# Hybrid block of attention, gated convolution and gated feed-forward with modulated norms

A Trainium2 kernel in Tile, and a series of changes to it. Each change is traced through the code, then its result is given.

The kernel keeps 512 tokens as 16 tiles of 128 features and multiplies in float32r, each operand split into a high and a low part so that `mm3` adds three products in PSUM. Small matrix-vector products for the modulation run as `fillers` between the projections, on VectorE or on GpSimd with ScalarE, while SyncE issues the loads. Queries, keys, convolution groups 0 to 6 and context keys and values share eight PSUM banks in `psA`; attention then runs in 16 units of 256 queries each, followed by the output projection and a feed-forward over 44 hidden tiles. Dependencies tracked per tile keep reads and writes of the same bytes in the order of the code, and a rotating slot passes to its next tile only after the earlier tile's accesses are done.

## The inputs

The reference program's inputs, by name, type and shape:

~~~text
x: float32 [1, 512, 2048]
c: float32 [1, 2048]
ctx: float32 [1, 256, 2048]
c_ctx: float32 [2048]
w_ada: float32 [1, 2048, 12288]
b_ada: float32 [1, 12288]
norm1_w: float32 [1, 2048]
w_in: float32 [1, 2048, 4608]
q_norm_w: float32 [1, 128]
k_norm_w: float32 [1, 128]
conv_w: float32 [1, 3, 1024]
attn_out_norm_w: float32 [1, 1024]
conv_out_norm_w: float32 [1, 1024]
w_o: float32 [1, 2048, 2048]
norm2_w: float32 [1, 2048]
w_ffn_up: float32 [1, 2048, 11264]
ffn_conv_w: float32 [1, 3, 11264]
w_ffn_down: float32 [1, 5632, 2048]
final_norm_w: float32 [2048]
~~~

## The kernel

This version passes the check below.

~~~python
import math
from contextlib import ExitStack
import numpy as np
import concourse.bass as bass
import concourse.tile as tile
from concourse import mybir
from concourse._compat import with_exitstack
F32 = mybir.dt.float32
F32R = mybir.dt.float32r
AF = mybir.ActivationFunctionType
ALU = mybir.AluOpType
MUL, ADD, SUB, POW = ALU.mult, ALU.add, ALU.subtract, ALU.pow
P = 128
D = 2048
KT = D // P
T = 512
NT = T // P
C = 256
S = T + C
H = 8
HKV = 2
GRID_W = 64
DFF = 5632
FT = DFF // P
CH = 4
EPS = 1e-6
THETA = 10000.0
COLS = [
    ("b_ada", 96), ("norm1_w", 16), ("norm2_w", 16), ("final_norm_w", 16),
    ("q_norm_w", 1), ("k_norm_w", 1), ("attn_out_norm_w", 8), ("conv_out_norm_w", 8),
    ("conv_w", 24), ("ffn_conv_w", 264),
]
COFF = {}
_o = 0
for _n, _w in COLS:
    COFF[_n] = _o
    _o += _w
NCOL = _o
def r(ap):
    return ap.bitcast(F32R)
@with_exitstack
def tile_hybrid_block(ctx: ExitStack, tc: tile.TileContext, a: dict, out: bass.AP):
    nc = tc.nc
    pe, act, dve, pool, sp = nc.tensor, nc.scalar, nc.vector, nc.gpsimd, nc.sync
    PS = bass.MemoryType.PSUM
    cp = ctx.enter_context(tc.tile_pool(name="cp", bufs=1))
    sm = ctx.enter_context(tc.tile_pool(name="sm", bufs=4))
    wp = ctx.enter_context(tc.tile_pool(name="wp", bufs=3))
    hx = ctx.enter_context(tc.tile_pool(name="hx", bufs=40))
    tp = ctx.enter_context(tc.tile_pool(name="tp", bufs=7))
    dp = ctx.enter_context(tc.tile_pool(name="dp", bufs=1, space=bass.MemoryType.DRAM))
    def big(name):
        return hx.tile([P, T], F32, tag="hx", name=name)
    def tmp(name, n=T):
        return tp.tile([P, T], F32, tag="t", name=name)[:, :n]
    cols = cp.tile([P, NCOL], F32, name="cols")
    sp.dma_start(out=cols, in_=a["cols"])
    ident = cp.tile([P, P], F32, name="ident")
    sp.dma_start(out=ident, in_=a["ident"])
    def col(name, i):
        o = COFF[name] + i
        return cols[:, o:o + 1]
    ones = cp.tile([P, P], F32, name="ones")
    dve.memset(ones, 1.0)
    half = cp.tile([P, 8], F32, name="half")
    dve.memset(half, -0.5)
    sel = cp.tile([P, H, H], F32, name="sel")
    dve.memset(sel, 0.0)
    for h in range(H):
        dve.memset(sel[:, h, h:h + 1], 1.0)
    mod = cp.tile([P, 96], F32, name="mod")
    modc = cp.tile([P, 32], F32, name="modc")
    sil = cp.tile([P, D], F32, name="sil")
    rstd_c = cp.tile([P, T], F32, name="rstd_c")
    accs = cp.tile([P, T], F32, name="accs")
    kraw = [cp.tile([P, T], F32, name=f"kraw{i}") for i in range(HKV)]
    cacc, rcx = rstd_c[:, :C], rstd_c[:, C:]
    acca, rstd_a = kraw
    xp = dp.tile([P, KT, T], F32, name="xp")
    yd = dp.tile([P, 8, T], F32, name="yd")
    warm = sm.tile([P, 8], F32, tag="warm", name="warm", bufs=1)
    pool.tensor_tensor(out=warm, in0=ones[:, :8], in1=half, op=POW)
    def split_w(wr, n, eng=None):
        wh = wp.tile([P, 1024], F32, tag="wh", name="wh")
        wl = wp.tile([P, 1024], F32, tag="wl", name="wl")
        act.copy(r(wh[:, :n]), wr[:, :n])
        (eng or dve).tensor_tensor(out=r(wl[:, :n]), in0=wr[:, :n], in1=wh[:, :n], op=SUB)
        return wh, wl
    behind = [None]
    def fetch_w(dst, src):
        behind[0] = sp.dma_start(out=dst, in_=src).ins.name
    def fetch(dst, src):
        i = sp.dma_start(out=dst, in_=src).ins
        if behind[0] is not None:
            tc.add_manual_dep(i, behind[0], mybir.DependencyInfo(
                mybir.DependencyClass.NoSync, mybir.DependencyReason.DATA), reason="pace")
    def load_w(src, n, eng=None):
        wr = wp.tile([P, 1024], F32, tag="wr", name="wr", bufs=4)
        fetch_w(wr[:, :n], src)
        return split_w(wr, n, eng)
    def mm3(ps, wh, wl, xh, xl, start, stop):
        pe.matmul(ps, r(wh), r(xh), start=start, stop=False)
        pe.matmul(ps, r(wh), r(xl), start=False, stop=False)
        pe.matmul(ps, r(wl), r(xh), start=False, stop=stop)
    def matvec(src, s, dst, tile_, eng=None, add=None):
        acc = sm.tile([P, 2], F32, tag="acc", name="acc")
        for i in range(2):
            wr = tile_()
            fetch(wr, src[:, 1024 * i:1024 * (i + 1)])
            si = s[:, i * 1024:(i + 1) * 1024]
            if eng is None:
                dve.tensor_tensor_reduce(out=wr, in0=wr, in1=si, op0=MUL, op1=ADD,
                                         scale=1.0, scalar=0.0, accum_out=acc[:, i:i + 1])
            else:
                eng.tensor_tensor(out=wr, in0=wr, in1=si, op=MUL)
                act.activation(wr, wr, AF.Identity, accum_out=acc[:, i:i + 1])
        if add is None:
            dve.tensor_tensor(out=dst, in0=acc[:, 0:1], in1=acc[:, 1:2], op=ADD)
        else:
            dve.scalar_tensor_tensor(out=dst, in0=acc[:, 0:1], scalar=acc[:, 1:2], in1=add,
                                     op0=ADD, op1=ADD)
    def ada(j, s, dst, tile_, eng=None):
        matvec(a["w_ada"][j], s, dst, tile_, eng, col("b_ada", j))
    def scale1(dst, w):
        dve.tensor_scalar(out=dst, in0=dst, scalar1=1.0, scalar2=w, op0=ADD, op1=MUL)
    def rstd_cols(src, n, width):
        v = sm.tile([P, 16], F32, tag="rv", name="rv")[:, :n]
        dve.tensor_scalar(out=v, in0=src, scalar1=1.0 / width, scalar2=EPS, op0=MUL, op1=ADD)
        q = sm.tile([P, 16], F32, tag="rq", name="rq")[:, :n]
        for i in range(0, n, 8):
            e = min(i + 8, n)
            pool.tensor_tensor(out=q[:, i:e], in0=v[:, i:e], in1=half[:, :e - i], op=POW)
        return q
    def spread(q, nt, psb):
        dg = tmp("dg", nt * P)
        for t in range(nt):
            dve.tensor_scalar(out=dg[:, t * P:(t + 1) * P], in0=ident, scalar1=q[:, t:t + 1],
                              scalar2=None, op0=MUL)
        pe.matmul(psb, ones, dg, start=True, stop=True)
    def rstd_bcast(acc, nt, width, psum, dst):
        ps = psum("st")
        for t in range(nt):
            pe.matmul(ps[:, 2 * t:2 * t + 2], acc[:, t * P:(t + 1) * P], ones[:, :2],
                      start=True, stop=True)
        q = rstd_cols(ps[:, 0:2 * nt:2], nt, width)
        spread(q, nt, ps[:, :nt * P])
        act.copy(dst, ps[:, :nt * P])
    def shift_split(t, bias, hi, lo):
        act.activation(r(hi), t, AF.Identity, bias=bias)
        dve.scalar_tensor_tensor(out=r(lo), in0=t, scalar=bias, in1=hi, op0=ADD, op1=SUB)
    def conv3(dst, src, w, w0, w1, w2):
        act.activation(dst, src, AF.Identity, scale=w1)
        n = w
        dve.scalar_tensor_tensor(out=dst[:, 1:n], in0=src[:, :n - 1], scalar=w0,
                                 in1=dst[:, 1:n], op0=MUL, op1=ADD)
        dve.scalar_tensor_tensor(out=dst[:, :n - 1], in0=src[:, 1:n], scalar=w2,
                                 in1=dst[:, :n - 1], op0=MUL, op1=ADD)
    def add_square(acc, src, first, n=T, eng=None):
        if first:
            act.activation(acc, src, AF.Square)
        else:
            s = tmp("sq", n)
            act.activation(s, src, AF.Square)
            (eng or pool).tensor_tensor(out=acc, in0=acc, in1=s, op=ADD)
    arx = ctx.enter_context(ExitStack())
    arp = arx.enter_context(tc.tile_pool(name="arp", bufs=3, side="right"))
    def ar_tile():
        return arp.tile([P, 1024], F32, tag="ar", name="ar")
    def wr_tile():
        return wp.tile([P, 1024], F32, tag="wr", name="wr", bufs=4)
    psx = ctx.enter_context(ExitStack())
    psA = psx.enter_context(tc.tile_pool(name="psA", bufs=8, space=PS, reuse_waits="tile"))
    def psum(name):
        return psA.tile([P, T], F32, tag="ps", name=name)
    def load_silu(dst, src):
        rows = [wr_tile() for _ in range(2)]
        for i in range(2):
            sp.dma_start(out=rows[i][0:1, :],
                         in_=src[i * 1024:(i + 1) * 1024].rearrange("(o k) -> o k", o=1))
        for j in range(4):
            ps = psum("cb")
            pe.matmul(ps, ones[0:1, :], rows[j // 2][0:1, (j % 2) * T:(j % 2 + 1) * T],
                      start=True, stop=True)
            act.activation(dst[:, j * T:(j + 1) * T], ps, AF.Silu)
    hh = [big(f"hh{k}") for k in range(KT)]
    hl = [big(f"hl{k}") for k in range(KT)]
    qraw = [None] * H
    NQ = 7
    with tc.tile_pool(name="xpl", bufs=16) as xpl:
        load_silu(sil, a["c"])
        xt = []
        acc, rx = kraw[1], rstd_c
        def sh1(k):
            ada(k, sil, mod[:, k:k + 1], ar_tile)
        g0 = [psum(f"g0_{i}") for i in range(NQ)]
        for k in range(KT):
            x = xpl.tile([P, T], F32, tag="x", name="x")
            fetch(x, a["x"][:, k])
            xt.append(x)
            sc = mod[:, 16 + k:17 + k]
            ada(16 + k, sil, sc, ar_tile)
            scale1(sc, col("norm1_w", k))
            act.activation(r(hh[k]), x, AF.Identity, scale=sc)
            dve.scalar_tensor_tensor(out=r(hl[k]), in0=x, scalar=sc, in1=hh[k], op0=MUL, op1=SUB)
            wh, wl = load_w(a["w_g0"][k], NQ * P, pool)
            add_square(acc, x, k == 0, eng=dve)
            for i in range(NQ):
                sl = slice(i * P, (i + 1) * P)
                mm3(g0[i], wh[:, sl], wl[:, sl], hh[k], hl[k], k == 0, k == KT - 1)
        sh1(0)
        rstd_bcast(acc, NT, D, psum, rx)
        for i in range(NQ):
            qraw[i] = big(f"q{i}")
            dve.tensor_tensor(out=qraw[i], in0=g0[i], in1=rx, op=MUL)
        g0 = [psum(f"g1_{i}") for i in range(7)]
        for k in range(KT):
            if k + 1 < KT:
                sh1(k + 1)
            t = tmp("hm")
            dve.scalar_tensor_tensor(out=t, in0=xt[k], scalar=mod[:, 16 + k:17 + k], in1=rx,
                                     op0=MUL, op1=MUL)
            shift_split(t, mod[:, k:k + 1], hh[k], hl[k])
            wh, wl = load_w(a["w_g1"][k], 7 * P, pool)
            for i in range(7):
                sl = slice(i * P, (i + 1) * P)
                mm3(g0[i], wh[:, sl], wl[:, sl], hh[k], hl[k], k == 0, k == KT - 1)
    ab = ctx.enter_context(ExitStack())
    kvp = ab.enter_context(tc.tile_pool(name="kvp", bufs=1, reuse_waits="tile"))
    cs = kvp.tile([P, T], F32, name="cs")
    sn = kvp.tile([P, T], F32, name="sn")
    Kh = [kvp.tile([P, S], F32, name=f"Kh{i}") for i in range(HKV)]
    Kl = [kvp.tile([P, S], F32, name=f"Kl{i}") for i in range(HKV)]
    Vh = kvp.tile([P, S // P, HKV * P], F32, name="Vh")
    Vl = kvp.tile([P, S // P, HKV * P], F32, name="Vl")
    qs = kvp.tile([P, NT, H], F32, name="qs")
    qsn = kvp.tile([P, NT, H], F32, name="qsn")
    qb = kvp.tile([P, H], F32, name="qb")
    with tc.tile_pool(name="scp", bufs=1, reuse_waits="tile") as scp:
        silc = scp.tile([P, D], F32, tag="row", name="silc")
        qacc = scp.tile([P, 2, H], F32, tag="qacc", name="qacc")
        shb = {}
        def shift_row(i):
            shb[i] = scp.tile([P, 2 * T], F32, tag="shb", name="shb")
            for j in range(2):
                ps = psum("shb")
                o = 8 * i + 4 * j
                spread(mod[:, o:o + 4], 4, ps)
                act.copy(shb[i][:, j * T:(j + 1) * T], ps)
        def shift_dot(i, h):
            wr = ar_tile()
            fetch(wr, a["w_qt"][h, :, 1024 * i:1024 * (i + 1)])
            dve.tensor_tensor_reduce(out=wr, in0=wr, in1=shb[i], op0=MUL, op1=ADD, scale=1.0,
                                     scalar=0.0, accum_out=qacc[:, i, h:h + 1])
        fillers = []
        def fill(n):
            for _ in range(n):
                if fillers:
                    fillers.pop(0)()
        def ctx_stat(k):
            x = tmp("cx", C)
            sp.dma_start(out=x, in_=a["ctx"][:, k])
            add_square(cacc, x, k == 0, C)
        def ada_c(j):
            ada(j, silc, modc[:, j:j + 1], ar_tile, pool if j % 3 == 2 else None)
            if j >= 16:
                scale1(modc[:, j:j + 1], col("norm1_w", j - 16))
        load_silu(silc, a["c_ctx"])
        shift_row(0)
        dots = [lambda i=i, h=h: shift_dot(i, h) for i in range(2) for h in range(NQ)]
        dots.insert(NQ, lambda: shift_row(1))
        dots.append(lambda: dve.tensor_tensor(out=qb[:, :NQ], in0=qacc[:, 0, :NQ],
                                                in1=qacc[:, 1, :NQ], op=ADD))
        cq = []
        for j in range(32):
            cq.append(lambda j=j: ada_c(j))
            if j % 2:
                cq.append(lambda j=j: ctx_stat(j // 2))
        while dots:
            fillers += [dots.pop(0), cq.pop(0)]
        fillers += cq
        for j in range(32, 38):
            fillers.append(lambda j=j: ada(j, sil, mod[:, j:j + 1], ar_tile, pool if j % 2 else None))
        def conv_group(g, pb, pc, ph):
            c = tmp("cc")
            act.copy(c, pc)
            dve.tensor_tensor(out=c, in0=c, in1=ph, op=MUL)
            u = tmp("cu")
            conv3(u, c, T, col("conv_w", g), col("conv_w", 8 + g), col("conv_w", 16 + g))
            dve.tensor_tensor(out=u, in0=u, in1=pb, op=MUL)
            add_square(accs, u, g == 0)
            if g < 7:
                sp.dma_start(out=yd[:, g], in_=u)
            return u
        def project(m, ps=None):
            ps = psum("pj") if ps is None else ps
            for hf in range(2):
                wh, wl = load_w(a["w_in"][m, :, hf * 1024:(hf + 1) * 1024], 1024)
                for kk in range(8):
                    k = hf * 8 + kk
                    sl = slice(kk * P, (kk + 1) * P)
                    mm3(ps, wh[:, sl], wl[:, sl], hh[k], hl[k], k == 0, k == KT - 1)
            return ps
        def tables(w):
            sp.dma_start(out=cs, in_=a["cos"])
            sp.dma_start(out=sn, in_=a["sin"])
            act.activation(cs, cs, AF.Identity, scale=w)
            act.activation(sn, sn, AF.Identity, scale=w)
        def rope(src, dst, eng):
            t2 = tmp("r2")
            for qd in range(4):
                i0, o0 = qd * 32, (qd ^ 1) * 32
                eng.tensor_tensor(out=t2[o0:o0 + 32, :], in0=src[i0:i0 + 32, :],
                                  in1=sn[i0:i0 + 32, :], op=MUL)
            eng.tensor_tensor(out=dst, in0=src, in1=cs, op=MUL)
            eng.tensor_tensor(out=dst, in0=dst, in1=t2, op=ADD)
        def head_rows(sqs, n):
            ps = psum("hr")
            nh = len(sqs)
            for i, s in enumerate(sqs):
                pe.matmul(ps[:nh, :n], sel[:, i, :nh], s, start=i == 0, stop=i == nh - 1)
            rows = tmp("rows", n)
            act.copy(rows[:nh], ps[:nh, :n])
            pt = psum("ht")
            for t in range(n // P):
                pe.transpose(pt[:, t * nh:(t + 1) * nh], rows[:nh, t * P:(t + 1) * P],
                             ident[:nh, :nh])
            return pt
        kst = []
        def k_evac(i, ps):
            act.copy(kraw[i], ps)
            s = tmp("ksq")
            act.activation(s, ps, AF.Square)
            kst.append(s)
        def q_finish(h):
            if h >= H:
                return
            q = tmp("qf")
            if h < NQ:
                act.activation(q, qraw[h], AF.Identity, bias=qb[:, h:h + 1])
            else:
                act.copy(q, qraw[h])
            s = tmp("qsq")
            act.activation(s, q, AF.Square)
            rope(q, qraw[h], pool)
            pe.matmul(hr[:H, :], sel[:, h, :], s, start=h == 0, stop=h == H - 1)
        def k_finish():
            tables(col("k_norm_w", 0))
            pt = head_rows(kst, T)
            q = rstd_cols(pt[:, :8], 8, P)
            for i in range(HKV):
                t = tmp("kr")
                rope(kraw[i], t, pool)
                psb = psum("kb")
                spread(q[:, i:8:2], NT, psb)
                dve.tensor_tensor(out=t, in0=t, in1=psb, op=MUL)
                act.copy(r(Kh[i][:, :T]), t)
                dve.tensor_tensor(out=r(Kl[i][:, :T]), in0=t, in1=Kh[i][:, :T], op=SUB)
        k_evac(0, g0[6])
        ps = project(9)
        conv_group(0, g0[0], g0[1], g0[2])
        fill(4)
        k_evac(1, ps)
        ps = project(7)
        conv_group(1, g0[3], g0[4], g0[5])
        fill(4)
        qraw[7] = big("q7")
        act.copy(qraw[7], ps)
        k_finish()
        todo = list(range(H))
        def triplet(g, n):
            ps = []
            for i, m in enumerate((20, 28, 12)):
                ps.append(project(m + g))
                if 4 <= g < 7 and todo:
                    q_finish(todo.pop(0))
                fill(n)
            conv_group(g, ps[2], ps[0], ps[1])
        triplet(2, 4)
        triplet(3, 4)
        tables(col("q_norm_w", 0))
        hr = psum("qr")
        for g in range(4, 7):
            triplet(g, 4)
        while len(fillers) > 6:
            fill(1)
        rstd_bcast(cacc, C // P, D, psum, rcx)
        pv = [psum(f"v{t}") for t in range(NT // 2)]
        pck, pcv = psum("ck"), psum("cv")
        def half_bank(ps, i):
            return ps[:, i * 256:(i + 1) * 256]
        def mm3_half(ps, i, wh, wl, xh, xl, k):
            o = half_bank(ps, i)
            first, last = k == 0 and i == 0, k == KT - 1 and i == 1
            pe.matmul(o, r(wh), r(xh), start=first, stop=False, skip_group_check=True)
            pe.matmul(o, r(wh), r(xl), start=False, stop=False, skip_group_check=True)
            pe.matmul(o, r(wl), r(xh), start=False, stop=last, skip_group_check=True)
        def v_chunk(ch):
            wh, wl = load_w(a["w_v"][:, ch * 1024:(ch + 1) * 1024], 1024)
            for kk in range(4):
                k = ch * 4 + kk
                sl = slice(kk * 256, (kk + 1) * 256)
                for t in range(NT):
                    ts = slice(t * P, (t + 1) * P)
                    mm3_half(pv[t // 2], t % 2, hh[k][:, ts], hl[k][:, ts], wh[:, sl], wl[:, sl], k)
        def v_evac(t, ps):
            act.copy(r(Vh[:, t, :]), ps)
            dve.tensor_tensor(out=r(Vl[:, t, :]), in0=ps, in1=Vh[:, t, :], op=SUB)
        def ctx_kv(k2):
            wh, wl = load_w(a["w_kv"][k2], 1024)
            for kk in range(2):
                k = k2 * 2 + kk
                x = tmp("cx", C)
                sp.dma_start(out=x, in_=a["ctx"][:, k])
                dve.scalar_tensor_tensor(out=x, in0=x, scalar=modc[:, 16 + k:17 + k], in1=rcx,
                                         op0=MUL, op1=MUL)
                hc = tmp("hc")
                hi, lo = hc[:, :C], hc[:, C:]
                shift_split(x, modc[:, k:k + 1], hi, lo)
                for i in range(HKV):
                    sl = slice(kk * 512 + i * P, kk * 512 + (i + 1) * P)
                    mm3_half(pck, i, wh[:, sl], wl[:, sl], hi, lo, k)
                sl = slice(kk * 512 + 256, kk * 512 + 512)
                for t in range(C // P):
                    ts = slice(t * P, (t + 1) * P)
                    mm3_half(pcv, t, hi[:, ts], lo[:, ts], wh[:, sl], wl[:, sl], k)
        def ctx_finish():
            for t in range(C // P):
                v_evac(NT + t, half_bank(pcv, t))
            sqs = []
            for i in range(HKV):
                s = tmp("csq", C)
                act.activation(s, half_bank(pck, i), AF.Square)
                sqs.append(s)
            pt = head_rows(sqs, C)
            q = rstd_cols(pt[:, :4], 4, P)
            for i in range(HKV):
                psb = psum("kb")
                spread(q[:, i:4:2], C // P, psb[:, :C])
                kb = tmp("kbs", C)
                act.copy(kb, psb[:, :C])
                t = tmp("kct", C)
                dve.scalar_tensor_tensor(out=t, in0=half_bank(pck, i), scalar=col("k_norm_w", 0),
                                         in1=kb, op0=MUL, op1=MUL)
                act.copy(r(Kh[i][:, T:]), t)
                dve.tensor_tensor(out=r(Kl[i][:, T:]), in0=t, in1=Kh[i][:, T:], op=SUB)
        for ch in range(4):
            v_chunk(ch)
            ctx_kv(2 * ch)
            ctx_kv(2 * ch + 1)
            fill(1)
        for t in range(NT):
            v_evac(t, half_bank(pv[t // 2], t % 2))
        ctx_finish()
        def q_scales():
            rows = tmp("rows")
            act.copy(rows[:H], hr[:H, :])
            pt = psum("qt")
            for t in range(NT):
                pe.transpose(pt[:, t * H:(t + 1) * H], rows[:H, t * P:(t + 1) * P], ident[:H, :H])
            for t in range(NT):
                q = rstd_cols(pt[:, t * H:(t + 1) * H], H, P)
                dve.tensor_scalar(out=qs[:, t, :], in0=q, scalar1=P ** -0.5, scalar2=None, op0=MUL)
                dve.tensor_scalar(out=qsn[:, t, :], in0=q, scalar1=-(P ** -0.5), scalar2=None,
                                  op0=MUL)
        q_scales()
    psx.close()
    with tc.tile_pool(name="psS", bufs=2, space=PS, reuse_waits="tile") as psS, \
            tc.tile_pool(name="psB", bufs=1, space=PS, reuse_waits="tile") as psB, \
            tc.tile_pool(name="pp", bufs=4, reuse_waits="tile") as pp:
        def psum(name, bufs=1):
            return psB.tile([P, T], F32, tag=name, name=name, bufs=bufs)
        ah, al = [], []
        units = [(h, pr) for h in range(H) for pr in range(2)]
        qhl, probs = {}, {}
        def split_q(h):
            qh, ql = tmp("qh"), tmp("ql")
            act.copy(r(qh), qraw[h])
            pool.tensor_tensor(out=r(ql), in0=qraw[h], in1=qh, op=SUB)
            qhl[h] = (qh, ql)
        def scores(u):
            h, pr = units[u]
            kv = h // (H // HKV)
            qh, ql = qhl[h]
            probs[u] = []
            for tt in range(2):
                t = pr * 2 + tt
                ts = slice(t * P, (t + 1) * P)
                sc = psS.tile([P, 2 * T], F32, tag="sc", name="sc")
                for o, n in ((0, T), (T, C)):
                    sl = slice(o, o + n)
                    pe.matmul(sc[:, sl], r(qh[:, ts]), r(Kh[kv][:, sl]), start=True, stop=False)
                    pe.matmul(sc[:, sl], r(qh[:, ts]), r(Kl[kv][:, sl]), start=False, stop=False)
                    pe.matmul(sc[:, sl], r(ql[:, ts]), r(Kh[kv][:, sl]), start=False, stop=True)
                st = sm.tile([P, 4], F32, tag="st4", name="st4", bufs=8)
                dve.reduce_max(out=st[:, 0:1], in_=sc[:, :S], axis=mybir.AxisListType.X)
                dve.tensor_tensor(out=st[:, 1:2], in0=st[:, 0:1], in1=qsn[:, t, h:h + 1], op=MUL)
                p_ = pp.tile([P, S], F32, tag="p", name="p")
                act.activation(p_, sc[:, :S], AF.Exp, bias=st[:, 1:2], scale=qs[:, t, h:h + 1],
                               accum_out=st[:, 2:3])
                dve.reciprocal(st[:, 3:4], st[:, 2:3])
                if tt:
                    act.activation(p_, p_, AF.Identity, scale=st[:, 3:4])
                else:
                    dve.tensor_scalar(out=p_, in0=p_, scalar1=st[:, 3:4], scalar2=None, op0=MUL)
                probs[u].append(p_)
        def values(u):
            h, pr = units[u]
            kv = h // (H // HKV)
            Pn = probs.pop(u)
            if pr == 0:
                ah.append(big("ah"))
                al.append(big("al"))
            hi, lo = ah[h], al[h]
            po = psum("po")[:, :256]
            for k2 in range(S // P // 2):
                pt = psum("pt", 2)
                for kk in range(2):
                    for tt in range(2):
                        k = k2 * 2 + kk
                        pe.transpose(pt[:, kk * 256 + tt * P:kk * 256 + (tt + 1) * P],
                                     Pn[tt][:, k * P:(k + 1) * P], ident)
                ph, pl = big("ph"), big("pl")
                act.copy(r(ph), pt)
                dve.tensor_tensor(out=r(pl), in0=pt, in1=ph, op=SUB)
                for kk in range(2):
                    k = k2 * 2 + kk
                    vs = slice(kv * P, (kv + 1) * P)
                    mm3(po, Vh[:, k, vs], Vl[:, k, vs], ph[:, kk * 256:(kk + 1) * 256],
                        pl[:, kk * 256:(kk + 1) * 256], k == 0, k == S // P - 1)
            ts = slice(pr * 256, (pr + 1) * 256)
            add_square(acca[:, ts], po, h == 0, 256)
            act.activation(r(hi[:, ts]), po, AF.Identity, scale=col("attn_out_norm_w", h))
            dve.scalar_tensor_tensor(out=r(lo[:, ts]), in0=po, scalar=col("attn_out_norm_w", h),
                                     in1=hi[:, ts], op0=MUL, op1=SUB)
        split_q(0)
        scores(0)
        scores(1)
        pc, ph, pb = project(27, psum("pt", 2)), project(35, psum("pt", 2)), project(19, psum("oc"))
        y7 = conv_group(7, pb, pc, ph)
        ch_, cl_ = [], []
        for g in range(8):
            hi, lo = big("ch"), big("cl")
            if g < 7:
                y = tmp("y")
                sp.dma_start(out=y, in_=yd[:, g])
            else:
                y = y7
            act.activation(r(hi), y, AF.Identity, scale=col("conv_out_norm_w", g))
            dve.scalar_tensor_tensor(out=r(lo), in0=y, scalar=col("conv_out_norm_w", g),
                                     in1=hi, op0=MUL, op1=SUB)
            ch_.append(hi)
            cl_.append(lo)
        rstd_bcast(accs, NT, 1024, lambda n: psum("oc"), rstd_c)
        for u in range(len(units)):
            if 1 < u + 1 < len(units):
                if units[u + 1][1] == 0:
                    split_q(units[u + 1][0])
                scores(u + 1)
            values(u)
        later = [j for k in range(KT) for j in (64 + k, 48 + k)]
        early = list(range(38, 48))
        def ada2(n, eng=None):
            for _ in range(n):
                if later:
                    j = later.pop(0)
                    ada(j, sil, mod[:, j:j + 1], ar_tile, eng)
                    if j >= 64:
                        scale1(mod[:, j:j + 1], col("norm2_w", j - 64))
        for m in range(KT):
            if early:
                j = early.pop(0)
                ada(j, sil, mod[:, j:j + 1], ar_tile, pool if j % 2 else None)
            ps = psum("oc")
            wh, wl = load_w(a["w_o"][m, :, 1024:], 1024, pool)
            for k in range(8):
                sl = slice(k * P, (k + 1) * P)
                mm3(ps, wh[:, sl], wl[:, sl], ch_[k], cl_[k], k == 0, k == 7)
            xr = (cs, sn)[m % 2]
            sp.dma_start(out=xr, in_=a["x"][:, m])
            dve.scalar_tensor_tensor(out=ps, in0=ps, scalar=mod[:, 32 + m:33 + m], in1=rstd_c,
                                     op0=MUL, op1=MUL)
            dve.tensor_tensor(out=xr, in0=ps, in1=xr, op=ADD)
            sp.dma_start(out=xp[:, m], in_=xr)
            ada2(1)
    ab.close()
    psD = ctx.enter_context(tc.tile_pool(name="psD", bufs=8, space=PS, reuse_waits="tile"))
    def psum(name):
        return psD.tile([P, T], F32, tag="ps", name=name)
    xsp = ctx.enter_context(tc.tile_pool(name="xsp", bufs=16, reuse_waits="tile"))
    xs = []
    rstd_bcast(acca, NT, 1024, psum, rstd_a)
    for m in range(KT):
        ps = psum("oa")
        wh, wl = load_w(a["w_o"][m, :, :1024], 1024, pool)
        for k in range(8):
            sl = slice(k * P, (k + 1) * P)
            mm3(ps, wh[:, sl], wl[:, sl], ah[k], al[k], k == 0, k == 7)
        x = xsp.tile([P, T], F32, tag="xs", name="xs")
        sp.dma_start(out=x, in_=xp[:, m])
        dve.scalar_tensor_tensor(out=ps, in0=ps, scalar=mod[:, 32 + m:33 + m], in1=rstd_a,
                                 op0=MUL, op1=MUL)
        dve.tensor_tensor(out=x, in0=ps, in1=x, op=ADD)
        add_square(accs, x, m == 0, eng=dve if m > 12 else pool)
        xs.append(x)
        ada2(1)
    rx2 = rstd_c
    rstd_bcast(accs, NT, D, psum, rx2)
    arx.close()
    fp = ctx.enter_context(tc.tile_pool(name="fp", bufs=8, reuse_waits="tile"))
    def gate(i, pa, pg):
        ua, ug = tmp("ua"), tmp("ug")
        conv3(ua, pa, T, col("ffn_conv_w", i), col("ffn_conv_w", 88 + i),
              col("ffn_conv_w", 176 + i))
        conv3(ug, pg, T, col("ffn_conv_w", 44 + i), col("ffn_conv_w", 132 + i),
              col("ffn_conv_w", 220 + i))
        act.activation(ug, ug, AF.Silu)
        pool.tensor_tensor(out=ua, in0=ua, in1=ug, op=MUL)
        if (i // CH) % 2:
            hi, lo = big("fh"), big("fl")
        else:
            hi = fp.tile([P, T], F32, tag="hid", name="fh")
            lo = fp.tile([P, T], F32, tag="hid", name="fl")
        act.copy(r(hi), ua)
        pool.tensor_tensor(out=r(lo), in0=ua, in1=hi, op=SUB)
        return hi, lo
    hh, hl, hid = [], [], []
    g0 = [psum(f"u0_{i}") for i in range(6)]
    for k in range(KT):
        t = tmp("hm")
        dve.scalar_tensor_tensor(out=t, in0=xs[k], scalar=mod[:, 64 + k:65 + k], in1=rx2,
                                 op0=MUL, op1=MUL)
        hi, lo = big("hh"), big("hl")
        shift_split(t, mod[:, 48 + k:49 + k], hi, lo)
        hh.append(hi)
        hl.append(lo)
        wh, wl = load_w(a["w_u0"][k], 6 * P)
        for i in range(6):
            sl = slice(i * P, (i + 1) * P)
            mm3(g0[i], wh[:, sl], wl[:, sl], hi, lo, k == 0, k == KT - 1)
    for i in range(3):
        hid.append(gate(i, g0[i], g0[3 + i]))
    def up(m):
        ps = psum("up")
        for hf in range(2):
            wh, wl = load_w(a["w_up"][m, :, hf * 1024:(hf + 1) * 1024], 1024)
            for kk in range(8):
                k = hf * 8 + kk
                sl = slice(kk * P, (kk + 1) * P)
                mm3(ps, wh[:, sl], wl[:, sl], hh[k], hl[k], k == 0, k == KT - 1)
        return ps
    def down(c, ts=slice(0, T), last=False):
        n = ts.stop - ts.start
        for m2 in range(KT // 2):
            wh, wl = load_w(a["w_dn"][c, :, m2 * 1024:(m2 + 1) * 1024], 1024)
            for mm in range(2):
                m = m2 * 2 + mm
                ps = psum("dn")[:, :n]
                for kk in range(CH):
                    sl = slice((mm * CH + kk) * P, (mm * CH + kk + 1) * P)
                    hi, lo = hid[c * CH + kk]
                    mm3(ps, wh[:, sl], wl[:, sl], hi[:, ts], lo[:, ts], kk == 0, kk == CH - 1)
                x = xs[m][:, ts]
                dve.scalar_tensor_tensor(out=x, in0=ps, scalar=mod[:, 80 + m:81 + m],
                                         in1=x, op0=MUL, op1=ADD)
                if last:
                    add_square(accs[:, ts], x, m == 0, n, eng=dve if m > 12 else pool)
    g2 = [80 + j for j in range(16)]
    for i in range(3, FT):
        pa = up(i)
        pg = up(FT + i)
        hid.append(gate(i, pa, pg))
        for _ in range(4):
            if g2:
                j = g2.pop(0)
                ada(j, sil, mod[:, j:j + 1], wr_tile)
        if i % CH == 2 and i > CH:
            down(i // CH - 1)
    rf = rstd_c
    for hf in range(2):
        ts = slice(hf * 256, (hf + 1) * 256)
        down(FT // CH - 1, ts, True)
        rstd_bcast(accs[:, ts], 2, D, psum, rf[:, ts])
        for m2 in range(KT // 2):
            t = tmp("of").rearrange("p (a n) -> p a n", a=2)
            for mm in range(2):
                m = m2 * 2 + mm
                x = xs[m][:, ts]
                if m2 % 3 == 2:
                    act.activation(x, x, AF.Identity, scale=col("final_norm_w", m))
                    pool.tensor_tensor(out=t[:, mm], in0=x, in1=rf[:, ts], op=MUL)
                else:
                    dve.scalar_tensor_tensor(out=t[:, mm], in0=x, scalar=col("final_norm_w", m),
                                             in1=rf[:, ts], op0=MUL, op1=MUL)
            sp.dma_start(out=out[:, 2 * m2:2 * m2 + 2, ts], in_=t)
def _pk(w, m_tiles):
    k, m = w.shape
    return w.reshape(k // P, P, m_tiles, m // m_tiles).transpose(2, 1, 0, 3)
def _layout(inputs):
    i = {k: np.asarray(v) for k, v in inputs.items()}
    d = {}
    d["x"] = i["x"][0].T.reshape(KT, P, T).transpose(1, 0, 2)
    d["ctx"] = i["ctx"][0].T.reshape(KT, P, C).transpose(1, 0, 2)
    d["c"] = i["c"][0]
    d["c_ctx"] = i["c_ctx"]
    d["w_ada"] = i["w_ada"][0].T.reshape(96, P, D)
    w_in = i["w_in"][0]
    d["w_in"] = _pk(w_in, 36).reshape(36, P, D)
    t = w_in.reshape(KT, P, 36, P)
    d["w_g0"] = t[:, :, :7].reshape(KT, P, 7 * P)
    d["w_g1"] = t[:, :, [12, 20, 28, 13, 21, 29, 8]].reshape(KT, P, 7 * P)
    d["w_qt"] = w_in[:, :7 * P].T.reshape(7, P, D)
    d["w_v"] = w_in[:, 1280:1536].reshape(KT, P, 256).transpose(1, 0, 2).reshape(P, KT * 256)
    d["w_kv"] = w_in[:, 1024:1536].reshape(KT // 2, 2, P, 512).transpose(0, 2, 1, 3).reshape(KT // 2, P, 1024)
    d["w_o"] = _pk(i["w_o"][0], KT).reshape(KT, P, D)
    w_up = i["w_ffn_up"][0]
    d["w_up"] = _pk(w_up, 88).reshape(88, P, D)
    d["w_u0"] = w_up.reshape(KT, P, 88, P)[:, :, [0, 1, 2, 44, 45, 46]].reshape(KT, P, 6 * P)
    w_dn = i["w_ffn_down"][0]
    d["w_dn"] = w_dn.reshape(FT // CH, CH, P, KT, P).transpose(0, 2, 3, 1, 4).reshape(FT // CH, P, KT * CH * P)
    cs = []
    for n, w in COLS:
        v = i[n]
        if n in ("conv_w", "ffn_conv_w"):
            v = v[0]
        cs.append(v.reshape(w, P).T)
    d["cols"] = np.concatenate(cs, axis=1)
    d["ident"] = np.eye(P, dtype=np.float32)
    hf = P // 4
    freqs = (np.float32(THETA) ** (-np.arange(hf, dtype=np.float32) / np.float32(hf))).astype(np.float32)
    tok = np.arange(T)
    pos = np.stack([tok // GRID_W, tok % GRID_W]).astype(np.float32)
    ang = (pos[:, None, :] * freqs[None, :, None]).astype(np.float32)
    cos, sin = np.cos(ang), np.sin(ang)
    d["cos"] = np.stack([cos, cos], axis=1).reshape(P, T)
    d["sin"] = np.stack([sin, -sin], axis=1).reshape(P, T)
    return {k: np.ascontiguousarray(v, dtype=np.float32) for k, v in d.items()}
def kernel(**inputs):
    import concourse.bacc as _bacc
    import concourse.tile as _tile
    from concourse.bass_utils import run_bass_kernel_spmd as _run
    arrays = _layout(inputs)
    nc = _bacc.Bacc("TRN2", target_bir_lowering=False, num_devices=1)
    feeds, aps = {}, {}
    for name, v in arrays.items():
        feeds[f"in_{name}_dram"] = v
        aps[name] = nc.dram_tensor(f"in_{name}_dram", v.shape, F32, kind="ExternalInput").ap()
    out = nc.dram_tensor("out_0_dram", (P, KT, T), F32, kind="ExternalOutput").ap()
    with _tile.TileContext(nc, schedule_with_timeline_sim=True) as tc:
        tile_hybrid_block(tc, aps, out)
    res = _run(nc, [feeds], core_ids=[0]).results[0]["out_0_dram"]
    res = np.asarray(res).reshape(P, KT, T).transpose(2, 1, 0).reshape(1, T, D)
    return np.ascontiguousarray(res)
~~~

## The check

Each version is built for the chip and then run in the instruction-level simulator with its race detector on. The run must end, and the outputs must be finite and agree with the reference within bounds. A version can fail by a data race (a PSUM bank conflict among them), a semaphore race, a deadlock, NaN or inf, wrong values, a read of memory that it has not written, or a refusal by the build. The simulator fills memory that was never written with NaN and refuses most reads of bytes that still belong to an earlier tile. Tile gives a tile its slot at its first write; tiles of one tag take their slots in the order in which the code first writes them, while other ready work may be reordered; a deadlock over slots is found when the kernel is built.

## Change 1, to the kernel above

~~~diff
--- before.py
+++ after.py
@@ -74,7 +74,7 @@
     rstd_c = cp.tile([P, T], F32, name="rstd_c")
     accs = cp.tile([P, T], F32, name="accs")
     kraw = [cp.tile([P, T], F32, name=f"kraw{i}") for i in range(HKV)]
-    cacc, rcx = rstd_c[:, :C], rstd_c[:, C:]
+    cacc, rcx = kraw[0][:, :C], kraw[0][:, C:]
     acca, rstd_a = kraw
     xp = dp.tile([P, KT, T], F32, name="xp")
     yd = dp.tile([P, 8, T], F32, name="yd")
@@ -386,12 +386,16 @@
         rstd_bcast(cacc, C // P, D, psum, rcx)
         pv = [psum(f"v{t}") for t in range(NT // 2)]
         pck, pcv = psum("ck"), psum("cv")
+        zero = tmp("zero")
+        dve.memset(zero, 0.0)
+        for ps in pv + [pck, pcv]:
+            pe.matmul(ps, r(zero[:, :P]), r(zero), start=True, stop=False, skip_group_check=True)
         def half_bank(ps, i):
             return ps[:, i * 256:(i + 1) * 256]
         def mm3_half(ps, i, wh, wl, xh, xl, k):
             o = half_bank(ps, i)
-            first, last = k == 0 and i == 0, k == KT - 1 and i == 1
-            pe.matmul(o, r(wh), r(xh), start=first, stop=False, skip_group_check=True)
+            last = k == KT - 1 and i == 1
+            pe.matmul(o, r(wh), r(xh), start=False, stop=False, skip_group_check=True)
             pe.matmul(o, r(wh), r(xl), start=False, stop=False, skip_group_check=True)
             pe.matmul(o, r(wl), r(xh), start=False, stop=last, skip_group_check=True)
         def v_chunk(ch):
~~~

The change moves `cacc` and `rcx` from `rstd_c` to the halves of `kraw[0]`, and opens the banks of `pv`, `pck` and `pcv` with matmuls on a zeroed tile instead of a first `start=True` in `mm3_half`. Two things are to be checked: whether every read of `kraw[0]` by `k_finish` precedes the first `ctx_stat` write, and whether `r(zero)` is a legal operand that leaves each bank zero.

`k_evac(0, g0[6])` copies head 0's raw keys into `kraw[0]`, and `k_finish` reads them through `rope(kraw[i], t, pool)`. Two `fill(4)` calls stand between. The line `fillers += [dots.pop(0), cq.pop(0)]` alternates two lists, and `cq` begins with `ada_c(0)`, `ada_c(1)`, `ctx_stat(0)`. Counted from zero, `ctx_stat(0)` is filler 5, and the second `fill(4)` pops fillers 4 to 7. Its `add_square` has `first` true, so one `act.activation` writes squares of the context over `kraw[0][:, :256]` before `k_finish` is reached.

`zero` is fully written by `memset`, and `r` only bitcasts its 4-byte elements, so the operand stays all zero bits. The product covers 128 partitions and 512 columns, one 2 KiB bank, with `start=True`. It stores zeros and sets the written-bits, and the later `start=False` products add onto zero. This place holds.

Tracked order therefore makes `rope` take context squares as the keys of tokens 0 to 255. They are finite, and query heads 0 to 3, whose `kv` is 0, score against them: the output is wrong.

Verdict: it gives wrong values.

Result: the version gave wrong values.

~~~text
output 0 (1, 512, 2048): relative error 5.102e-01 (under 2e-2 is asked for); farthest at (0, 421, 1688): -9.308452606201172 for 8.081019401550293
~~~

## Change 2, to the kernel above

~~~diff
--- before.py
+++ after.py
@@ -74,7 +74,7 @@
     rstd_c = cp.tile([P, T], F32, name="rstd_c")
     accs = cp.tile([P, T], F32, name="accs")
     kraw = [cp.tile([P, T], F32, name=f"kraw{i}") for i in range(HKV)]
-    cacc, rcx = rstd_c[:, :C], rstd_c[:, C:]
+    cacc, rcx = kraw[0][:, :C], kraw[0][:, C:]
     acca, rstd_a = kraw
     xp = dp.tile([P, KT, T], F32, name="xp")
     yd = dp.tile([P, 8, T], F32, name="yd")
@@ -268,16 +268,15 @@
         shift_row(0)
         dots = [lambda i=i, h=h: shift_dot(i, h) for i in range(2) for h in range(NQ)]
         dots.insert(NQ, lambda: shift_row(1))
-        dots.append(lambda: dve.tensor_tensor(out=qb[:, :NQ], in0=qacc[:, 0, :NQ],
-                                                in1=qacc[:, 1, :NQ], op=ADD))
-        cq = []
+        dots.append(lambda: dve.tensor_tensor(out=qb, in0=qacc[:, 0, :], in1=qacc[:, 1, :], op=ADD))
         for j in range(32):
-            cq.append(lambda j=j: ada_c(j))
+            fillers.append(lambda j=j: ada_c(j))
             if j % 2:
-                cq.append(lambda j=j: ctx_stat(j // 2))
-        while dots:
-            fillers += [dots.pop(0), cq.pop(0)]
-        fillers += cq
+                fillers.append(lambda j=j: ctx_stat(j // 2))
+            elif dots:
+                fillers.append(dots.pop(0))
+        fillers += dots
+        nfill = len(fillers)
         for j in range(32, 38):
             fillers.append(lambda j=j: ada(j, sil, mod[:, j:j + 1], ar_tile, pool if j % 2 else None))
         def conv_group(g, pb, pc, ph):
@@ -288,11 +287,9 @@
             conv3(u, c, T, col("conv_w", g), col("conv_w", 8 + g), col("conv_w", 16 + g))
             dve.tensor_tensor(out=u, in0=u, in1=pb, op=MUL)
             add_square(accs, u, g == 0)
-            if g < 7:
-                sp.dma_start(out=yd[:, g], in_=u)
-            return u
-        def project(m, ps=None):
-            ps = psum("pj") if ps is None else ps
+            sp.dma_start(out=yd[:, g], in_=u)
+        def project(m):
+            ps = psum("pj")
             for hf in range(2):
                 wh, wl = load_w(a["w_in"][m, :, hf * 1024:(hf + 1) * 1024], 1024)
                 for kk in range(8):
@@ -358,28 +355,25 @@
         k_evac(0, g0[6])
         ps = project(9)
         conv_group(0, g0[0], g0[1], g0[2])
-        fill(4)
+        fill(3)
         k_evac(1, ps)
         ps = project(7)
         conv_group(1, g0[3], g0[4], g0[5])
-        fill(4)
+        fill(3)
         qraw[7] = big("q7")
         act.copy(qraw[7], ps)
         k_finish()
-        todo = list(range(H))
         def triplet(g, n):
-            ps = []
-            for i, m in enumerate((20, 28, 12)):
-                ps.append(project(m + g))
-                if 4 <= g < 7 and todo:
-                    q_finish(todo.pop(0))
-                fill(n)
-            conv_group(g, ps[2], ps[0], ps[1])
-        triplet(2, 4)
-        triplet(3, 4)
-        tables(col("q_norm_w", 0))
-        hr = psum("qr")
-        for g in range(4, 7):
+            pc = project(20 + g)
+            fill(n)
+            ph = project(28 + g)
+            if g == 6:
+                tables(col("q_norm_w", 0))
+            fill(n)
+            pb = project(12 + g)
+            fill(n)
+            conv_group(g, pb, pc, ph)
+        for g in range(2, 7):
             triplet(g, 4)
         while len(fillers) > 6:
             fill(1)
@@ -443,10 +437,13 @@
                                          in1=kb, op0=MUL, op1=MUL)
                 act.copy(r(Kh[i][:, T:]), t)
                 dve.tensor_tensor(out=r(Kl[i][:, T:]), in0=t, in1=Kh[i][:, T:], op=SUB)
+        hr = psum("qr")
         for ch in range(4):
             v_chunk(ch)
             ctx_kv(2 * ch)
             ctx_kv(2 * ch + 1)
+            q_finish(2 * ch)
+            q_finish(2 * ch + 1)
             fill(1)
         for t in range(NT):
             v_evac(t, half_bank(pv[t // 2], t % 2))
@@ -463,12 +460,24 @@
                 dve.tensor_scalar(out=qsn[:, t, :], in0=q, scalar1=-(P ** -0.5), scalar2=None,
                                   op0=MUL)
         q_scales()
+        triplet(7, 1)
+        rstd_bcast(accs, NT, 1024, psum, rstd_c)
     psx.close()
     with tc.tile_pool(name="psS", bufs=2, space=PS, reuse_waits="tile") as psS, \
             tc.tile_pool(name="psB", bufs=1, space=PS, reuse_waits="tile") as psB, \
             tc.tile_pool(name="pp", bufs=4, reuse_waits="tile") as pp:
         def psum(name, bufs=1):
             return psB.tile([P, T], F32, tag=name, name=name, bufs=bufs)
+        ch_, cl_ = [], []
+        for g in range(8):
+            hi, lo = big("ch"), big("cl")
+            y = tmp("y")
+            sp.dma_start(out=y, in_=yd[:, g])
+            act.activation(r(hi), y, AF.Identity, scale=col("conv_out_norm_w", g))
+            dve.scalar_tensor_tensor(out=r(lo), in0=y, scalar=col("conv_out_norm_w", g),
+                                     in1=hi, op0=MUL, op1=SUB)
+            ch_.append(hi)
+            cl_.append(lo)
         ah, al = [], []
         units = [(h, pr) for h in range(H) for pr in range(2)]
         qhl, probs = {}, {}
@@ -534,27 +543,10 @@
                                      in1=hi[:, ts], op0=MUL, op1=SUB)
         split_q(0)
         scores(0)
-        scores(1)
-        pc, ph, pb = project(27, psum("pt", 2)), project(35, psum("pt", 2)), project(19, psum("oc"))
-        y7 = conv_group(7, pb, pc, ph)
-        ch_, cl_ = [], []
-        for g in range(8):
-            hi, lo = big("ch"), big("cl")
-            if g < 7:
-                y = tmp("y")
-                sp.dma_start(out=y, in_=yd[:, g])
-            else:
-                y = y7
-            act.activation(r(hi), y, AF.Identity, scale=col("conv_out_norm_w", g))
-            dve.scalar_tensor_tensor(out=r(lo), in0=y, scalar=col("conv_out_norm_w", g),
-                                     in1=hi, op0=MUL, op1=SUB)
-            ch_.append(hi)
-            cl_.append(lo)
-        rstd_bcast(accs, NT, 1024, lambda n: psum("oc"), rstd_c)
         for u in range(len(units)):
-            if 1 < u + 1 < len(units):
-                if units[u + 1][1] == 0:
-                    split_q(units[u + 1][0])
+            if u + 1 < len(units):
+                if units[u + 1][1] == 1 and units[u][0] + 1 < H:
+                    split_q(units[u][0] + 1)
                 scores(u + 1)
             values(u)
         later = [j for k in range(KT) for j in (64 + k, 48 + k)]
~~~

The change moves `cacc` and `rcx` into `kraw[0]`, reorders the fillers and `q_finish`, widens the `qb` add, and runs group 7 and the `ch_`/`cl_` preparation before attention. Two things are to be checked: whether every element of `qacc` that the `qb` add reads has been written, and whether `k_finish` has read `kraw[0]` before `ctx_stat` first writes `cacc`.

`qacc` is `[P, 2, H]` with `H = 8`. Its only writer is `shift_dot`, through `accum_out=qacc[:, i, h:h + 1]`, and `dots` builds it for `h in range(NQ)`, columns 0 to 6. The add now takes `qacc[:, 0, :]` and `qacc[:, 1, :]`, 16 columns of which 14 have a writer. Column 7 of both rows is read unwritten. `q_finish` uses `qb` only under `if h < NQ`, so on a chip that column would do no harm, but the simulator refuses the read.

Each `j` now adds two fillers: `ada_c(0)`, a dot, `ada_c(1)`, `ctx_stat(0)`, and so on. `ctx_stat(0)` is filler 3. The first `fill(3)` pops 0 to 2 and the second pops 3 to 5, both before `k_finish`. So `kraw[0][:, :256]` is overwritten with context squares before `rope` reads it, a second fault that would spoil head 0's keys on a chip too.

That damage is finite, written data and would show only in the final comparison. The add, filler 61, runs during `triplet(6)` and stops the run at `qacc` first.

Verdict: it reads memory that it has not written, or goes out of bounds.

Result: the version read memory that it had not written, or went out of bounds.

~~~text
RuntimeError: Attempt to read data for sbuf tensor qacc_1531 (id: 314) accessed memory that's partially uninitialized
~~~

## Change 3, to the kernel above

~~~diff
--- before.py
+++ after.py
@@ -268,8 +268,7 @@
         shift_row(0)
         dots = [lambda i=i, h=h: shift_dot(i, h) for i in range(2) for h in range(NQ)]
         dots.insert(NQ, lambda: shift_row(1))
-        dots.append(lambda: dve.tensor_tensor(out=qb[:, :NQ], in0=qacc[:, 0, :NQ],
-                                                in1=qacc[:, 1, :NQ], op=ADD))
+        dots.append(lambda: dve.tensor_tensor(out=qb, in0=qacc[:, 0, :], in1=qacc[:, 1, :], op=ADD))
         cq = []
         for j in range(32):
             cq.append(lambda j=j: ada_c(j))
~~~

The change widens the add that forms `qb` from the first `NQ` columns of `qacc` to all `H` columns. Two things are to be checked: whether every column of `qacc` that the add reads has been written by `shift_dot`, and whether `q_finish` uses only columns of `qb` that hold a finished dot product.

`qacc` is allocated as `[P, 2, H]`, two rows of eight columns. Only `shift_dot(i, h)` writes it, one column per call by `accum_out=qacc[:, i, h:h + 1]`. The list `dots` holds those calls for `i in range(2)` and `h in range(NQ)` with `NQ = 7`, so 14 columns are written. No `memset` covers the tile. The changed add reads `qacc[:, 0, :]` and `qacc[:, 1, :]`, 16 columns, so column 7 of each row enters the add with no writer at all.

The add is the sixteenth entry of `dots` and so filler 30. The fills before `triplet(4)` pop 4 + 4 + 12 + 12 = 32 fillers, so `qb` is formed before the first `q_finish`. That function reads `qb[:, h:h + 1]` only under `if h < NQ`; for head 7 it takes `act.copy(q, qraw[h])`. The columns in use are finished sums.

On a chip the stray value in `qb[:, 7]` would never be consumed. The simulator's rule is broken all the same, because the add itself reads unwritten bytes of `qacc`.

Verdict: it reads memory that it has not written, or goes out of bounds.

Result: the version read memory that it had not written, or went out of bounds.

~~~text
RuntimeError: Attempt to read data for sbuf tensor qacc_1531 (id: 314) accessed memory that's partially uninitialized
~~~

## Change 4, to the kernel above

~~~diff
--- before.py
+++ after.py
@@ -469,6 +469,16 @@
             tc.tile_pool(name="pp", bufs=4, reuse_waits="tile") as pp:
         def psum(name, bufs=1):
             return psB.tile([P, T], F32, tag=name, name=name, bufs=bufs)
+        ch_, cl_ = [], []
+        for g in range(8):
+            hi, lo = big("ch"), big("cl")
+            y = tmp("y")
+            sp.dma_start(out=y, in_=yd[:, g])
+            act.activation(r(hi), y, AF.Identity, scale=col("conv_out_norm_w", g))
+            dve.scalar_tensor_tensor(out=r(lo), in0=y, scalar=col("conv_out_norm_w", g),
+                                     in1=hi, op0=MUL, op1=SUB)
+            ch_.append(hi)
+            cl_.append(lo)
         ah, al = [], []
         units = [(h, pr) for h in range(H) for pr in range(2)]
         qhl, probs = {}, {}
@@ -534,27 +544,10 @@
                                      in1=hi[:, ts], op0=MUL, op1=SUB)
         split_q(0)
         scores(0)
-        scores(1)
-        pc, ph, pb = project(27, psum("pt", 2)), project(35, psum("pt", 2)), project(19, psum("oc"))
-        y7 = conv_group(7, pb, pc, ph)
-        ch_, cl_ = [], []
-        for g in range(8):
-            hi, lo = big("ch"), big("cl")
-            if g < 7:
-                y = tmp("y")
-                sp.dma_start(out=y, in_=yd[:, g])
-            else:
-                y = y7
-            act.activation(r(hi), y, AF.Identity, scale=col("conv_out_norm_w", g))
-            dve.scalar_tensor_tensor(out=r(lo), in0=y, scalar=col("conv_out_norm_w", g),
-                                     in1=hi, op0=MUL, op1=SUB)
-            ch_.append(hi)
-            cl_.append(lo)
-        rstd_bcast(accs, NT, 1024, lambda n: psum("oc"), rstd_c)
         for u in range(len(units)):
-            if 1 < u + 1 < len(units):
-                if units[u + 1][1] == 0:
-                    split_q(units[u + 1][0])
+            if u + 1 < len(units):
+                if units[u + 1][1] == 1 and units[u][0] + 1 < H:
+                    split_q(units[u][0] + 1)
                 scores(u + 1)
             values(u)
         later = [j for k in range(KT) for j in (64 + k, 48 + k)]
~~~

The change builds `ch_` and `cl_` from `yd` before the attention units, removes the group 7 projections, their `conv_group` call and the `rstd_bcast` of `accs`, and issues `split_q` one unit earlier. Two things are to be checked: whether `yd[:, 7]` is written before the loop loads it, and whether `rstd_c` holds the convolution output's scale when the `w_o` loop multiplies by it.

`yd` is a DRAM tile `[P, 8, T]`, and its only writer is `conv_group`, under `if g < 7`. Groups 0 to 6 reach it, so `yd[:, 0]` to `yd[:, 6]` are stored. Group 7 was never stored there: its result was returned as `y7` and used straight from SBUF. The diff removes that call and loads `yd[:, g]` for every `g in range(8)`. At `g = 7` the DMA reads a slice of 128 by 512 values that nothing has written, and the simulator holds NaN in all of it.

`rstd_c` was filled by `rstd_bcast(accs, NT, 1024, ...)`, which is gone. Its last writers are now the `ctx_stat` fillers, with context sums of squares in columns 0 to 255, and `rstd_bcast(cacc, ...)`, with `rcx` in columns 256 to 511. The `w_o` loop multiplies by `in1=rstd_c`, so its scale is wrong too, a second fault.

That scale is finite and is used only after all the attention units. The load of `yd[:, 7]` comes before them, so the run breaks there.

Verdict: it produces NaN or inf.

Result: the version produced NaN or inf.

~~~text
NonfiniteError: yd_98 has 65536 nan elements, 100%
~~~

## Change 5, to the kernel above

~~~diff
--- before.py
+++ after.py
@@ -236,21 +236,12 @@
     qsn = kvp.tile([P, NT, H], F32, name="qsn")
     qb = kvp.tile([P, H], F32, name="qb")
     with tc.tile_pool(name="scp", bufs=1, reuse_waits="tile") as scp:
+        shb = scp.tile([P, D], F32, tag="row", name="shb")
+        for j in range(4):
+            ps = psum("shb")
+            spread(mod[:, 4 * j:4 * j + 4], 4, ps)
+            act.copy(shb[:, j * T:(j + 1) * T], ps)
         silc = scp.tile([P, D], F32, tag="row", name="silc")
-        qacc = scp.tile([P, 2, H], F32, tag="qacc", name="qacc")
-        shb = {}
-        def shift_row(i):
-            shb[i] = scp.tile([P, 2 * T], F32, tag="shb", name="shb")
-            for j in range(2):
-                ps = psum("shb")
-                o = 8 * i + 4 * j
-                spread(mod[:, o:o + 4], 4, ps)
-                act.copy(shb[i][:, j * T:(j + 1) * T], ps)
-        def shift_dot(i, h):
-            wr = ar_tile()
-            fetch(wr, a["w_qt"][h, :, 1024 * i:1024 * (i + 1)])
-            dve.tensor_tensor_reduce(out=wr, in0=wr, in1=shb[i], op0=MUL, op1=ADD, scale=1.0,
-                                     scalar=0.0, accum_out=qacc[:, i, h:h + 1])
         fillers = []
         def fill(n):
             for _ in range(n):
@@ -261,23 +252,16 @@
             sp.dma_start(out=x, in_=a["ctx"][:, k])
             add_square(cacc, x, k == 0, C)
         def ada_c(j):
-            ada(j, silc, modc[:, j:j + 1], ar_tile, pool if j % 3 == 2 else None)
+            ada(j, silc, modc[:, j:j + 1], ar_tile, pool if j % 2 else None)
             if j >= 16:
                 scale1(modc[:, j:j + 1], col("norm1_w", j - 16))
-        load_silu(silc, a["c_ctx"])
-        shift_row(0)
-        dots = [lambda i=i, h=h: shift_dot(i, h) for i in range(2) for h in range(NQ)]
-        dots.insert(NQ, lambda: shift_row(1))
-        dots.append(lambda: dve.tensor_tensor(out=qb[:, :NQ], in0=qacc[:, 0, :NQ],
-                                                in1=qacc[:, 1, :NQ], op=ADD))
-        cq = []
+        for i in range(NQ):
+            fillers.append(lambda i=i: matvec(a["w_qt"][i], shb, qb[:, i:i + 1], ar_tile))
+        fillers.append(lambda: load_silu(silc, a["c_ctx"]))
         for j in range(32):
-            cq.append(lambda j=j: ada_c(j))
+            fillers.append(lambda j=j: ada_c(j))
             if j % 2:
-                cq.append(lambda j=j: ctx_stat(j // 2))
-        while dots:
-            fillers += [dots.pop(0), cq.pop(0)]
-        fillers += cq
+                fillers.append(lambda j=j: ctx_stat(j // 2))
         for j in range(32, 38):
             fillers.append(lambda j=j: ada(j, sil, mod[:, j:j + 1], ar_tile, pool if j % 2 else None))
         def conv_group(g, pb, pc, ph):
~~~

The change builds `shb` as one full row sharing the tag `row` with `silc`, computes `qb` by `matvec` fillers, and makes `load_silu` for `silc` a filler too. Two things are to be checked: whether every read of `shb` precedes the first write of `silc` in their single slot, and whether the filler order completes `silc` before `ada_c` and `qb` before `q_finish`.

`shb` is written by four `act.copy` calls outside the fillers, from `mod` columns 0 to 15, which `sh1` has all produced. Seven `psA` banks hold the `g1` sums then, and the four `shb` sums use the eighth in turn. Readers of `shb` are seven `matvec` fillers with two `tensor_tensor_reduce` each, 14 reads, at filler positions 0 to 6. `silc` is first written inside `load_silu`, filler 7. The single `row` slot passes on only after those 14 reads, and they need only `shb`, `ar` and `acc` slots, and `w_qt` loads paced behind weight loads that stand earlier in the code, nothing made from `silc`. No wait can close on itself.

The two `fill(4)` calls pop fillers 0 to 7, so `load_silu` stands ahead of `ada_c(0)`, filler 8, and tracked reads of `silc` follow its writes. `triplet(2)` and `triplet(3)` pop 24 more before the first `q_finish`. All seven used columns of `qb` are issued by filler 6, and head 7 takes the `act.copy` branch. The list has 62 entries against 68 pops, so every `modc` column and `ctx_stat` precedes `ctx_kv`.

Verdict: it passes the check.

Result: the version passed the check.

## Change 6, to the kernel above

~~~diff
--- before.py
+++ after.py
@@ -390,8 +390,8 @@
             return ps[:, i * 256:(i + 1) * 256]
         def mm3_half(ps, i, wh, wl, xh, xl, k):
             o = half_bank(ps, i)
-            first, last = k == 0 and i == 0, k == KT - 1 and i == 1
-            pe.matmul(o, r(wh), r(xh), start=first, stop=False, skip_group_check=True)
+            last = k == KT - 1 and i == 1
+            pe.matmul(o, r(wh), r(xh), start=False, stop=False, skip_group_check=True)
             pe.matmul(o, r(wh), r(xl), start=False, stop=False, skip_group_check=True)
             pe.matmul(o, r(wl), r(xh), start=False, stop=last, skip_group_check=True)
         def v_chunk(ch):
~~~

The change makes every matmul in `mm3_half` run with `start=False`, including the first one issued into each bank of `pv`, `pck` and `pcv`. Two things are to be checked: whether the written-bits of half 0 are clear, or its data zero, when its `k == 0` matmul runs, and whether half 1 of the same bank also begins its sum free of an earlier tile's values.

`pv`, `pck` and `pcv` come from `psA`, whose eight slots of tag `ps` have been in use since `load_silu`. Since `k_finish` the tag has mostly served `pj` tiles, 15 of them in `triplet(2)` to `triplet(6)`. `project` writes each over all 512 columns: its first matmul has `start=True`, and 47 more follow with `start=False`. `conv_group` only reads the sums. The Trainium skill's page "PSUM — Partial Sum Buffer" states that only TensorE instructions change the written-bits, so a bank passes on with its bits set and its old sum inside. `v_chunk(0)` then issues `mm3_half(pv[0], 0, ...)` with `k == 0` and `start=False`: it adds to the bytes that the slot's earlier tile, most likely a `pj`, left there.

Half 1 never had a clearing matmul of its own. The former `first` on half 0 cleared the bits of the whole 2 KiB bank, so half 1's opening product overwrote. With no `start=True`, columns 256 to 511 also meet set bits and old data.

The accumulation into `v0` thus reads bytes that still belong to that earlier tile, which the simulator refuses; on a chip the sums would silently include them.

Verdict: it reads memory that it has not written, or goes out of bounds.

Result: the version read memory that it had not written, or went out of bounds.

~~~text
RuntimeError: Attempt to read data for psum tensor v0_3325 (id: 51) accessed memory that's potentially conflicting with
  - pj_2667 (line 174, id: 44)
~~~
